# A change to a kernel

A Trainium2 kernel in raw Bass. Each change is traced through the code before it is run; then its result is given, and at the end why.

## The inputs

From the reference program:

~~~python
D_MODEL = 1024
BATCH = 1
SEQ = 256
DEPTH = 2
CHUNK = 64
Q_BLOCK = 128
MLA_HEADS = 8
MLA_NOPE = 64
MLA_ROPE = 32
MLA_V = 64
Q_LORA = 384
KV_LORA = 256
ROPE_THETA = 10000.0
SB_HEADS = 8
SB_DIM = 64
C_HEADS = 16
C_DIM = 64
LEFT_CHUNKS = 8
BAND = (LEFT_CHUNKS + 1) * CHUNK
REL_CLIP = 256
D_FF = -(-8 * D_MODEL // (3 * 256)) * 256
EVEN_IN = Q_LORA + KV_LORA + MLA_ROPE + 3 * SB_HEADS * SB_DIM
MIX_EVEN = MLA_HEADS * MLA_V + SB_HEADS * SB_DIM
MIX_ODD = C_HEADS * C_DIM
N_EVEN = (DEPTH + 1) // 2
N_ODD = DEPTH // 2
RMS_EPS = 1e-6
N_META = 16
HEAD_DIM = 64
A_Q_HEADS = D_MODEL // HEAD_DIM
A_KV_HEADS = A_Q_HEADS // 4
IDX_HEADS = 8
IDX_DIM = 64
B_HEADS = D_MODEL // HEAD_DIM
D_FF_2 = 4 * D_MODEL
BLOCK = 128
TOPK_MAX = 256
EPS = 1e-6
N_A = DEPTH // 2
N_B = DEPTH - N_A
A_Q_W = A_Q_HEADS * HEAD_DIM
A_KV_W = A_KV_HEADS * HEAD_DIM
IDX_Q_W = IDX_HEADS * IDX_DIM
A_IN_W = A_SPLITS[-1] + IDX_HEADS
B_W = B_HEADS * HEAD_DIM
KV_IN_W = 2 * B_W + B_HEADS
def setup_inputs(seed=0):
    out = dict(first_inputs(seed))
    for name, value in second_inputs(seed + 1).items():
        if name != "x":
            out[name + "_2"] = value
    return out
def setup_inputs(seed=0):
    import zlib
    import numpy as np
    out = dict(_drawn_inputs(seed))
    spreads = {}
    factors = {'ev_g_cq': 3.222,
     'ev_g_ckv': 2.731,
     'a_q_gain_2': 8.0,
     'a_k_gain_2': 8.0,
     'kv_norm_2': 8.0,
     'kv_k_gain_2': 8.0,
     'b_q_gain_2': 8.0}
    for name, (base, spread) in spreads.items():
        noise = np.random.default_rng([zlib.crc32(name.encode()), seed]).standard_normal(out[name].shape)
        drawn = base * np.exp(spread * noise) if base else spread * noise
        out[name] = __import__('jax').numpy.asarray(drawn.astype(out[name].dtype))
    for name, factor in factors.items():
        out[name] = (out[name] * factor).astype(out[name].dtype)
    return out
~~~

## The kernel

This version passes the check below. Parts that the changes do not touch are left out, as marked.

~~~python
import math
from contextlib import ExitStack
import concourse.bass as bass
import numpy as np
from concourse import mybir
ALU = mybir.AluOpType
ACT = mybir.ActivationFunctionType
AX = mybir.AxisListType
F32 = mybir.dt.float32
F32R = mybir.dt.float32r
BF16 = mybir.dt.bfloat16
P = 128
D = 1024
DC = D // P
META = 16
SEQ = 256
T = META + SEQ
# ... lines 18 to 21 left out
HD = 64
# ... lines 23 to 28 left out
NEG = -1e30
# ... lines 30 to 55 left out
MIX_AT = {u: START["mix"] + j for j, u in enumerate(MIX)}
# ... lines 57 to 61 left out
DSA = [("ki", 0)] + [("qi", j) for j in range(4)] + [("dk", j) for j in range(2)] + [("dv", j) for j in range(2)] + [
    ("dq", j) for j in range(8)]
GAINS = ["mix0", "ffn0", "mix1", "ffn1", "final", "attn0", "mlp0", "kvn", "attn1", "mlp1"]
GCOL = {name: DC * i for i, name in enumerate(GAINS)}
GCOL.update(cq=80, ckv=83, aq=85, ak=86, kk=87, bq=88, fb=89, aqt=90)
NG = 91
CONSTS = [("ident", 128), ("headones", 128), ("laterneg", 128), ("allneg", 128),
          ("rotm", 128), ("before", 256), ("causal", 128), ("cos", T), ("sin", T),
          ("cosm", SEQ), ("sinm", SEQ), ("latemask", 384), ("rep", 128), ("tailsel", 8)]
# ... lines 71 to 94 left out
        self.sem, self.done, self.it, self.per, self.here = sem, 0, None, 0, 0
    def enter(self, it, per):
        self.it, self.per, self.here = it, per, 0
# ... lines 98 to 100 left out
        self.it, self.per, self.here = None, 0, 0
# ... lines 102 to 107 left out
def program(nc, stream, xT, metaT, gains, consts, relh, decay, out):
    with ExitStack() as ctx:
        def sb(name, cols, dt=F32):
            return ctx.enter_context(nc.sbuf_tensor(name, [P, cols], dt))
        def sem(name):
            return ctx.enter_context(nc.semaphore(name))
# ... lines 114 to 130 left out
        bias = sb("bias_columns", 3)
# ... lines 132 to 136 left out
        wi = sb("wi", 30)
# ... lines 138 to 149 left out
        x2_t = area(V0 + T, 3 * T).rearrange("p (b t) -> p b t", b=3)
# ... lines 151 to 170 left out
        hqt = area(K0 + 2 * T, 16)
# ... lines 172 to 188 left out
        def const(name):
            a, b = CCOL[name]
            return c_t[:, a:b]
# ... lines 192 to 203 left out
        bank = [ctx.enter_context(nc.psum_tensor(f"bank{i}", [P, 512], F32)) for i in range(8)]
# ... lines 205 to 214 left out
            "two_gains_ready meta_hi meta_lo meta_squares x2_squares x2_acc")
        x2_factor, x2_mean, x2_log, x2_logs, x2_done = sems("x2_factor x2_mean x2_log x2_logs x2_done")
        e_ready, t_ready, a_hi, a_lo, a_sq = sems("e_ready t_ready a_hi a_lo a_sq")
        v_turned, v_stored, v_cleared = sems("v_turned v_stored v_cleared")
        late_meta = sem("late_meta")
        y_sq, y_stat, y_rstd, y_norm, y_cos, y_sin, y_turned, y_done = sems(
            "y_sq y_stat y_rstd y_norm y_cos y_sin y_turned y_done")
        y_swapped = sems("y_swapped0 y_swapped1 y_swapped2 y_swapped3")
        s_ready, s_max, p_exp, p_norm, pt_ready, pt_copied, o_ready, o_hi, o_lo = sems(
            "s_ready s_max p_exp p_norm pt_ready pt_copied o_ready o_hi o_lo")
        z_ready, z_log, z_split, z_masked, z_sum, z_arg, z_exp, z_w, z_o, z_ohi, z_olo = sems(
            "z_ready z_log z_split z_masked z_sum z_arg z_exp z_w z_o z_ohi z_olo")
        c_ready, c_stored, c_masked, meta_copied = sems("c_ready c_stored c_masked meta_copied")
        c_loaded = sems("c_loaded0 c_loaded1")
        rel_loaded = sems("rel_loaded0 rel_loaded1")
        lat_hi, lat_lo, lat_sq, lat_stat, lat_rstd, kr_rot, kr_done = sems(
            "lat_hi lat_lo lat_sq lat_stat lat_rstd kr_rot kr_done")
        m_cos, m_sin, m_qdone, m_turned, m_vstored, m_kdone = sems(
            "m_cos m_sin m_qdone m_turned m_vstored m_kdone")
        m_swapped = sems("m_swapped0 m_swapped1")
        ki_copied, wi_scaled, wi_turned, wi_done, ix_ready, ix_relu, ix_acc, ix_mask, ix_clear = sems(
            "ki_copied wi_scaled wi_turned wi_done ix_ready ix_relu ix_acc ix_mask ix_clear")
        f_exp, f_log = sems("f_exp f_log")
        q_tables, q_neg, q_eps = sems("q_tables q_neg q_eps")
        t_q, t_gather, t_s, t_row, t_max, t_exp, t_p, t_pt, t_pts, t_o, t_ohi, t_olo = sems(
            "t_q t_gather t_s t_row t_max t_exp t_p t_pt t_pts t_o t_ohi t_olo")
        dve_chain, act_chain = sems("dve_chain act_chain")
        FIRST, WHOLE = slice(META, T), slice(0, T)
        def width(cols):
            return cols.stop - cols.start
        def split_hi(act, n, w=UNIT):
            s = n.mod(RING)
            act.wait_ge(w_loaded[s], (n.div(RING) + 1).times(16).value())
            if (n + (1 - RING)).c > 0:
                act.wait_ge(w_used, (n + (1 - RING)).value())
            act.activation(whi[:, s, 0:w], raw[:, s, 0:w], ACT.Copy).then_inc(w_hi, 1)
        def split_lo(dve, n, w=UNIT):
            s = n.mod(RING)
            dve.wait_ge(w_hi, (n + 1).value())
            dve.tensor_tensor(wlo[:, s, 0:w], raw[:, s, 0:w], whi[:, s, 0:w].bitcast(F32),
                              ALU.subtract).then_inc(w_lo, 1)
        def unit_mm(pe, n, dst, xhi, xlo, cols, chunks=DC, at=0, first=True, last=True, x=None, used=True, inside=None):
            s = n.mod(RING)
            pe.wait_ge(w_lo, (n + 1).value())
            for i in range(chunks):
# ... lines 260 to 268 left out
                mm = pe.matmul(dst, lo, a, start=False, stop=last and i == chunks - 1)
            if used:
                mm.then_inc(w_used, 1)
        def chunks_mm(pe, n, dst, xhi, xlo, cols, chunks, ready, first, last, used):
            s = n % RING
            pe.wait_ge(w_lo, n + 1)
            for i in chunks:
# ... lines 276 to 280 left out
                mm = pe.matmul(dst, lo, a, start=False, stop=last and i == chunks[-1])
            if used:
                mm.then_inc(w_used, 1)
# ... lines 284 to 286 left out
        def meta_act(act, m):
# ... lines 288 to 290 left out
            act.activation(uhi[:, m, 0:META], x, ACT.Copy, scale=gain("attn0", m)).then_inc(meta_hi, 1)
# ... lines 292 to 299 left out
        def norm_act(act, k, m, cols, name):
# ... lines 301 to 306 left out
            act.activation(uhi[:, m, cols], h[:, m, cols], ACT.Copy, scale=u_gain(k, name, m)).then_inc(u_hi, 1)
# ... lines 308 to 310 left out
            if k == BETWEEN:
                act.activation(x2_sq[:, m, cols], h[:, m, cols], ACT.Square, scale=gain(name, m)).then_inc(x2_squares, 1)
# ... lines 313 to 348 left out
        def norm_rstd(act, link, k, cols):
# ... lines 350 to 352 left out
            act.activation(lg[:, cols], bank[STAT][:, 0:width(cols)], ACT.Ln, scale=1.0 / D, bias=bias[:, 0:1]).then_inc(link.sem, 1)
            act.wait_ge(link.sem, link.next())
            if k != BETWEEN:
                act.activation(rstd[:, 0, cols], lg[:, cols], ACT.Exp, scale=-0.5).then_inc(rstd_ready, 1)
                return
            act.activation(x2_t[:, 0, FIRST], lg[:, FIRST], ACT.Exp, scale=-1.0).then_inc(x2_factor, 1)
            act.activation(rstd[:, 1, FIRST], lg[:, FIRST], ACT.Exp, scale=-0.5).then_inc(x2_factor, 1)
            act.wait_ge(x2_mean, 2)
            act.activation(x2_t[:, 2, :], x2_t[:, 1, :], ACT.Ln, scale=1.0 / D, bias=bias[:, 0:1]).then_inc(x2_log, 1)
            act.wait_ge(x2_logs, 1)
            act.activation(rstd[:, 0, :], x2_t[:, 2, :], ACT.Exp, scale=-0.5).then_inc(rstd_ready, 1)
        def between_dve(dve):
# ... lines 365 to 369 left out
            dve.tensor_copy(x2_t[:, 1, 0:META], bank[5][:, 0:META]).then_inc(x2_mean, 1)
            dve.wait_ge(x2_factor, 1)
            dve.tensor_tensor(x2_t[:, 1, FIRST], bank[5][:, FIRST], x2_t[:, 0, FIRST], ALU.mult).then_inc(x2_mean, 1)
            dve.wait_ge(x2_log, 1)
            dve.tensor_tensor(x2_t[:, 2, FIRST], x2_t[:, 2, FIRST], lg[:, FIRST], ALU.add).then_inc(x2_logs, 1)
# ... lines 375 to 392 left out
        def resid_act(act, link, name, kc, cols, norm, gname, ahead=0):
# ... lines 394 to 435 left out
        def swiglu_act(act, link, name, cols):
            with act.Fori(0, FC1 // 2) as it:
                link.enter(it, 4)
                n0, b0 = At(START[name], it, 4), At(BSTART[name], it, 4)
                for j in range(2):
# ... lines 441 to 443 left out
                    act.activation(e, gate[:, j, cols], ACT.Exp, scale=-1.0).then_inc(link.sem, 1)
                    act.wait_ge(link.sem, link.next())
                    act.activation(e, e, ACT.Ln, bias=bias[:, 1:2]).then_inc(link.sem, 1)
                    act.wait_ge(link.sem, link.next())
                    act.activation(e, e, ACT.Exp, scale=-1.0).then_inc(e_ready, 1)
# ... lines 449 to 530 left out
        def proj_pe(pe, name, kind, cols, norm, sum_norm=None, meanwhile=(), done=0, end=True):
# ... lines 532 to 534 left out
            def body(g, k, it, trips):
                def turn(j):
# ... lines 537 to 542 left out
                    if ta is not None:
                        pe.transpose(dst[0:META, 256:384], vy[:, (j + VTURN[name]) % 4, ta:ta + META], const("ident"))
                    pe.transpose(dst[:, 0:128], vy[:, (j + VTURN[name]) % 4, t0:t0 + 128], const("ident"))
                    pe.transpose(dst[:, 128:256], vy[:, (j + VTURN[name]) % 4, t1:t1 + 128], const("ident")).then_inc(v_turned, 1)
                def stat(j):
# ... lines 548 to 551 left out
                    pe.matmul(bank[5 + j % 2][:, 0:n_cols], const("headones"), ysq[:, j % 2, cols],
# ... lines 553 to 576 left out
        def proj_act(act, link, name, kind, cols, between=None, end=True):
            n_cols = width(cols)
            def body(g, k, it, trips):
                def rms(j):
# ... lines 581 to 585 left out
                    act.activation(lg[:, cols], bank[5 + j % 2][:, 0:n_cols], ACT.Ln, scale=1.0 / HD, bias=bias[:, 0:1]).then_inc(link.sem, 1)
                    act.wait_ge(link.sem, link.next())
                    act.activation(hr[:, j % 2, cols], lg[:, cols], ACT.Exp, scale=-0.5).then_inc(y_rstd, 1)
# ... lines 589 to 613 left out
        def late_turn_pe(pe, name, j, b, y):
# ... lines 615 to 617 left out
            if ta is not None:
                pe.transpose(dst[0:META, 256:384], y[:, ta:ta + META], const("ident"))
            pe.transpose(dst[:, 0:128], y[:, t0:t0 + 128], const("ident"))
            pe.transpose(dst[:, 128:256], y[:, t1:t1 + 128], const("ident")).then_inc(v_turned, 1)
# ... lines 622 to 633 left out
        def proj_dve(dve, link, name, kind, cols, first=None, scale=1.0, gcol=None, norm=0, between=None):
# ... lines 635 to 637 left out
            def body(g, k, it, trips):
# ... lines 639 to 644 left out
                for j in range(k):
# ... lines 646 to 648 left out
                    if kind == "plain":
                        dve.scalar_tensor_tensor(out=chunk_at(first, g + j, cols), in0=src, scalar=scale, in1=rstd[:, 0, cols],
# ... lines 651 to 681 left out
        def turn_pe(pe, a, i):
# ... lines 683 to 686 left out
            idn = const("ident")
# ... lines 688 to 709 left out
        def scale_dve(dve, link, a, i):
# ... lines 711 to 713 left out
            for t, (c0, w) in enumerate(((0, a.w0), (a.w0, a.w1))):
# ... lines 715 to 750 left out
        def pair_scores_pe(pe, a, s):
# ... lines 752 to 755 left out
            for i in pair:
                pe.matmul(sc[i % 2][:, 0:a.w0], a.q(i)[:, 0:128], a.k(i)[:, 0:a.w0], start=True, stop=True,
                          skip_group_check=True)
            for i in pair:
                pe.matmul(sc[i % 2][:, a.w0:a.w0 + a.w1], a.q(i)[:, 128:256], a.k(i)[:, 0:a.w1], start=True, stop=True,
                          skip_group_check=True).then_inc(s_ready, 1)
        def pair_values_pe(pe, a, s):
# ... lines 763 to 767 left out
            if a.pre:
                pe.wait_ge(meta_copied, s + 1)
                for i in pair:
                    pe.matmul(dst[i % 2][:, 0:256], a.va(i), probTA[:, 256 * (i % 2):256 * (i % 2) + 256], start=True, stop=False,
                              skip_group_check=True)
            for i in pair:
                pe.matmul(dst[i % 2][:, 0:256], a.v(i, 0), a.pt[:, i % 2, 0:256], start=not a.pre, stop=False, skip_group_check=True)
            for i in pair:
                mm = pe.matmul(dst[i % 2][:, 128:256], a.v(i, 1), a.pt[:, i % 2, 256:384], start=False, stop=True,
                               skip_group_check=True)
            mm.then_inc(o_ready, 1)
# ... lines 779 to 781 left out
        def biased_max_dve(dve, a, i):
# ... lines 783 to 797 left out
            for t, (c0, w) in enumerate(((0, a.w0), (a.w0, a.w1))):
                more = score[t][:, 0:w] if a is dsa else add[:, c0:c0 + w]
                c = 4 * (i // 2) + 2 * t + i % 2
                dve.tensor_tensor_reduce(out=a.bufs[i % a.n][:, c0:c0 + w], in0=sc[:, c0:c0 + w], in1=more,
                                         scale=nhq[:, c:c + 1] if a is dsa else -1.0, scalar=-NEG, op0=ALU.add, op1=ALU.min,
                                         accum_out=a.nmx[:, i % a.n, t:t + 1]).then_inc(s_max, 1)
        def pair_biased_exp_act(act, a, s):
            for i in (2 * s, 2 * s + 1):
                act.wait_ge(s_max, 2 * (a.head0 + i + 1))
                for t, (c0, w) in enumerate(((0, a.w0), (a.w0, a.w1))):
                    p = a.bufs[i % a.n][:, c0:c0 + w]
                    act.activation(p, p, ACT.Exp, scale=-1.0, bias=a.nmx[:, i % a.n, t:t + 1],
# ... lines 810 to 829 left out
        def band_pe(pe):
# ... lines 831 to 835 left out
            def last_early_turn():
# ... lines 837 to 840 left out
                pe.transpose(dst[:, 0:128], yb[:, v % 4, META:META + 128], const("ident"))
                pe.transpose(dst[:, 128:256], yb[:, v % 4, META + 128:T], const("ident")).then_inc(v_turned, 1)
# ... lines 843 to 873 left out
            for j, c in enumerate((6, 7, 7)):
# ... lines 875 to 911 left out
        def band_dve(dve, link):
            a, n0, b0, last = band, START["bqk"], BSTART["bqk"], band.pairs - 1
            def unit(j, first, scale):
                dve.wait_ge(w_used, n0 + j + 1)
                dve.scalar_tensor_tensor(out=chunk_at(first, At(j // 2), FIRST), in0=bank[2 + (b0 + j) % 2][:, 0:SEQ], scalar=scale,
# ... lines 917 to 923 left out
            for s in range(a.pairs):
# ... lines 925 to 927 left out
                unit(2 * s, Q0, HD ** -0.5)
# ... lines 929 to 948 left out
        def fox_pe(pe):
# ... lines 950 to 967 left out
            def stat(j):
                cols = fox_cols(j)
                pe.wait_ge(y_sq, r0 + j + 1)
                pe.matmul(block_bank(fox_at(j))[:, 0:width(cols)], const("headones"), ysq[:, j % 2, cols],
                          start=True, stop=True).then_inc(y_stat, 1)
            def last_early_turn():
# ... lines 974 to 977 left out
                pe.transpose(bank[5][0:META, 256:384], y[:, 0:META], const("ident"))
                pe.transpose(bank[5][:, 0:128], y[:, META:META + 128], const("ident"))
                pe.transpose(bank[5][:, 128:256], y[:, META + 128:T], const("ident")).then_inc(v_turned, 1)
# ... lines 981 to 1018 left out
            for j, c in enumerate((6, 7, 7)):
# ... lines 1020 to 1022 left out
        def fox_act(act, link):
# ... lines 1024 to 1029 left out
            def rms(j):
# ... lines 1031 to 1035 left out
                act.activation(lg[:, cols], bank[2 + (b0 + fox_at(j)) % 2][:, 0:width(cols)], ACT.Ln, scale=1.0 / HD,
                               bias=bias[:, 0:1]).then_inc(link.sem, 1)
                act.wait_ge(link.sem, link.next())
                act.activation(hr[:, j % 2, cols], lg[:, cols], ACT.Exp, scale=-0.5).then_inc(y_rstd, 1)
# ... lines 1040 to 1147 left out
        def first_pe(pe):
# ... lines 1149 to 1156 left out
            for s, (a, k) in enumerate(((0, QC), (QC, KVC))):
                pe.wait_ge(lat_sq, a + k)
                for i in range(k):
                    mm = pe.matmul(bank[5 + s][:, 0:SEQ], ones[:, :], latsq[:, a + i, FIRST], start=i == 0, stop=i == k - 1)
                mm.then_inc(lat_stat, 1)
# ... lines 1162 to 1167 left out
        def mix_turn_pe(pe, p):
# ... lines 1169 to 1173 left out
            for t in range(2):
                for i in range(2):
                    c = 128 * t + 64 * i
                    mm = pe.transpose(bank[6][:, c:c + 64], mk[64:128, 2 * p + i, 128 * t:128 * t + 128],
                                      const("ident")[64:128, 64:128])
            mm.then_inc(m_turned, 1)
# ... lines 1180 to 1247 left out
        def first_act(act, link):
# ... lines 1249 to 1252 left out
            for m in range(DC):
# ... lines 1254 to 1259 left out
                act.activation(uhi[:, m, FIRST], h[:, m, FIRST], ACT.Copy, scale=gain("mix0", m)).then_inc(u_hi, 1)
# ... lines 1261 to 1268 left out
            for i in range(QC + KVC + 1):
                if i + AHEAD >= EARLY:
                    split_hi(act, At(i + AHEAD))
                if i < QC + KVC:
# ... lines 1273 to 1275 left out
                    act.activation(ahi[:, 16 + i, FIRST], lat[:, i, FIRST], ACT.Copy, scale=g).then_inc(lat_hi, 1)
            for s, w in enumerate((QL, KVL)):
# ... lines 1278 to 1281 left out
                act.activation(lg[:, FIRST], bank[5 + s][:, 0:SEQ], ACT.Ln, scale=1.0 / w, bias=bias[:, 0:1]).then_inc(link.sem, 1)
                act.wait_ge(link.sem, link.next())
                act.activation(rstd[:, 1 + s, FIRST], lg[:, FIRST], ACT.Exp, scale=-0.5).then_inc(lat_rstd, 1)
# ... lines 1285 to 1321 left out
        def first_dve(dve, link):
# ... lines 1323 to 1330 left out
            dve.tensor_scalar(gains8[:, 0:1], gain("aq"), HD ** -0.5, None, ALU.mult).then_inc(consts_cast, 1)
            dve.tensor_scalar(gains8[:, 1:2], gain("bq"), HD ** -0.5, None, ALU.mult).then_inc(consts_cast, 1)
            dve.tensor_scalar(gains8[:, 2:3], gain("aqt"), HD ** -0.5, None, ALU.mult).then_inc(consts_cast, 1)
# ... lines 1334 to 1348 left out
            dve.tensor_copy(rowsb[:, :], const("rep")).then_inc(consts_cast, 1)
# ... lines 1350 to 1358 left out
        def mix_dve(dve, link):
            def unit(kind, i):
# ... lines 1361 to 1369 left out
                else:
                    dst, scale = (sbq, HD ** -0.5) if kind == "q" else (sbk, 1.0)
                    dve.scalar_tensor_tensor(out=dst[:, i, FIRST], in0=src[:, 0:SEQ], scalar=scale, in1=rstd[:, 0, FIRST],
# ... lines 1373 to 1421 left out
        def stick_z_pe(pe, s):
# ... lines 1423 to 1429 left out
            for b in range(2):
                mm = pe.matmul(bank[2 + b][:, 256:384], k[b][:, 128:256], q[b][:, 128:256], start=True, stop=True)
            mm.then_inc(z_ready, 1)
        def stick_sums_pe(pe, s):
            pe.wait_ge(z_masked, 2 * (s + 1))
            pe.wait_ge(z_split, 4 * (s + 1))
            for b in range(2):
                dst, x = bank[2 + b], nlk[:, b, :]
                pe.matmul(dst[:, 0:256], const("laterneg"), x[:, 0:256], start=True, stop=False, skip_group_check=True)
                pe.matmul(dst[:, 128:256], const("allneg"), x[:, 256:384], start=False, stop=True, skip_group_check=True)
                mm = pe.matmul(dst[:, 256:384], const("laterneg"), x[:, 256:384], start=True, stop=True, skip_group_check=True)
            mm.then_inc(z_sum, 1)
        def stick_values_pe(pe, s):
            pe.wait_ge(z_w, 2 * (s + 1))
            for t, cols, w in ((0, slice(0, 256), slice(0, 256)), (1, slice(128, 256), slice(256, 384))):
                for b in range(2):
                    c = L0 + s * 256 + t * 128 + 64 * b
                    mm = pe.matmul(bank[2][64 * b:64 * b + 64, cols], scr[:, c:c + 64], zlog[:, b, w], start=t == 0, stop=t == 1,
                                   skip_group_check=True)
            mm.then_inc(z_o, 1)
        def stick_logs_act(act, link, s, b):
# ... lines 1451 to 1456 left out
            act.activation(z, z, ACT.Exp, scale=-1.0).then_inc(link.sem, 1)
            act.wait_ge(link.sem, link.next())
            act.activation(z, z, ACT.Ln, bias=bias[:, 1:2]).then_inc(z_log, 1)
        def stick_exp_act(act, s):
            for b in range(2):
                act.wait_ge(z_arg, 2 * s + b + 1)
                act.activation(zlog[:, b, :], ls[:, b, :], ACT.Exp).then_inc(z_exp, 1)
# ... lines 1464 to 1477 left out
            dve.tensor_tensor(x, x, const("before").rearrange("p (c n) -> p c n", n=P), ALU.mult).then_inc(z_masked, 1)
# ... lines 1479 to 1481 left out
                dve.tensor_tensor(ls[:, b, :], ls[:, b, :], bank[2 + b][:, 0:384], ALU.add).then_inc(z_arg, 1)
        def stick_weights_dve(dve, s):
            for b in range(2):
                dve.wait_ge(z_exp, 2 * s + b + 1)
                x = diagonals(zlog[:, b, :])
                dve.tensor_tensor(x, x, const("before").rearrange("p (c n) -> p c n", n=P), ALU.mult).then_inc(z_w, 1)
        def stick_out_dve(dve, s):
            dve.wait_ge(z_ohi, s + 1)
            dve.tensor_tensor(alo[:, 4 + s, FIRST], bank[2][:, 0:256], ahi[:, 4 + s, FIRST].bitcast(F32),
                              ALU.subtract).then_inc(z_olo, 1)
        ROPED = {"ki": 0, "qi": 1, "dk": 5, "dq": 7}
        def dsa_bank(i):
            return bank[(BSTART["ki"] + i) % 4 if i < 15 else i - 9]
        def dsa_slot(i):
            name, j = DSA[i]
            return yb[:, (3 + j if name == "dv" else ROPED[name] + j) % 4, :]
        def rms_of(i):
            name, j = DSA[i]
            return RFIRST[name] + j if name in RFIRST else None
# ... lines 1501 to 1506 stand in the diff
        def dsa_swap_sp(sp, i):
            name, j = DSA[i]
            o = rope_of(i)
            if name == "dk":
                sp.wait_ge(y_norm, rms_of(i) + 1)
                y = y2[:, rms_of(i) % 2, :]
            else:
                sp.wait_ge(evac, BSTART["ki"] + i + 1)
                y = dsa_slot(i)
            if o >= 4:
                sp.wait_ge(y_sin, o - 3)
            if name == "ki":
                sp.wait_ge(wi_scaled, 1)
                sp.dma_start(y[64:128, :], y[0:64, :]).then_inc(ki_copied, 16)
            for p in range(0, P, 32):
                q = (p ^ 32) % (64 if name == "ki" else P)
                sp.dma_start(yr[p:p + 32, o % 4, :], y[q:q + 32, :]).then_inc(y_swapped[o % 4], 16)
        def dsa_pe(pe):
            n0, b0 = START["ki"], BSTART["ki"]
            def unit(i):
                pe.wait_ge(evac, b0 + i - 3)
                if i >= 4:
                    name, j = DSA[i - 4]
                    if name in RFIRST:
                        pe.wait_ge(y_rstd, RFIRST[name] + j + 1)
# ... lines 1532 to 1538 stand in the diff
                if i == 0:
                    norm_pe(pe, BETWEEN, WHOLE)
            def first(i):
                name, j = DSA[i]
                if name == "dk":
                    pe.wait_ge(y_sq, rms_of(i) + 1)
                    pe.matmul(dsa_bank(i)[:, 0:T], const("headones"), ysq[:, rms_of(i) % 2, :], start=True, stop=True).then_inc(y_stat, 1)
# ... lines 1546 to 1554 stand in the diff
                    pe.wait_ge(evac, b0 + i + 1)
                    t0, t1, ta = VTILES["dv"]
                    y, out_v = dsa_slot(i), dsa_bank(i)
                    pe.transpose(out_v[0:META, 256:384], y[:, ta:ta + META], const("ident"))
                    pe.transpose(out_v[:, 0:128], y[:, t0:t0 + 128], const("ident"))
                    pe.transpose(out_v[:, 128:256], y[:, t1:t1 + 128], const("ident")).then_inc(v_turned, 1)
            def second(i):
                name, j = DSA[i]
                if name == "ki":
                    pe.wait_ge(wi_scaled, 1)
                    for t in range(3):
                        w = min(128, T - 128 * t)
# ... lines 1567 to 1575 stand in the diff
                if p > 0:
                    pe.wait_ge(ix_relu, 6 * p)
                q, k = ([half(q_all[:, c, :], i) for i in range(2)] for c in (p, 4))
                for i in range(2):
                    pe.matmul(bank[4 + i][:, 0:128], q[i][:, 0:128], k[i][:, 0:128], start=True, stop=True, skip_group_check=True)
                for i in range(2):
                    pe.matmul(bank[4 + i][:, 128:384], q[i][:, 128:256], k[i][:, 0:256], start=True, stop=True, skip_group_check=True)
                for i in range(2):
                    pe.matmul(bank[6 + i][0:META, 0:T], q[i][:, 256:T], k[i][:, 0:T], start=True, stop=True).then_inc(ix_ready, 1)
            a = dsa
            def scores(s):
                pe.wait_ge(y_turned, ROPED["dq"] + s + 1)
                if s == 0:
                    pe.wait_ge(y_rstd, RFIRST["dq"] + 5)
                pair_scores_pe(pe, a, s)
            for i in range(len(DSA)):
                unit(i)
                if i == len(DSA) - 1:
                    scores(0)
                if i >= 1:
# ... lines 1596 to 1634 left out
                part(j, (7,), last=True)
            for j in range(3, DC):
                if j > 3:
                    pe.wait_ge(evac, BSTART["out2"] + j - 3)
                unit_mm(pe, At(START["out2"] + j), bank[OUT_BANKS["out2"][j]][:, 0:T], ahi, alo, WHOLE)
        def dsa_act(act, link):
            n0, b0 = START["ki"], BSTART["ki"]
            def square(i):
                r = rms_of(i)
                act.wait_ge(evac, b0 + i + 1)
                if r - 1 > 0:
                    act.wait_ge(y_stat, r - 1)
                act.activation(ysq[:, r % 2, :], dsa_slot(i), ACT.Square).then_inc(y_sq, 1)
            def rms(i):
                r = rms_of(i)
                act.wait_ge(y_stat, r + 1)
                if DSA[i][0] == "dq":
                    c, st = hq[:, DSA[i][1], :], dsa_bank(i)
                    j = DSA[i][1]
                    for t in range(2):
# ... lines 1655 to 1666 stand in the diff
                    act.wait_ge(y_norm, r - 1)
                if r > 0:
                    act.wait_ge(y_rstd, r)
                act.activation(lg[:, :], dsa_bank(i)[:, 0:T], ACT.Ln, scale=1.0 / HD, bias=bias[:, 0:1]).then_inc(link.sem, 1)
                act.wait_ge(link.sem, link.next())
                act.activation(hr[:, r % 2, :], lg[:, :], ACT.Exp, scale=-0.5).then_inc(y_rstd, 1)
            def store(i):
                j = DSA[i][1]
                act.wait_ge(v_turned, VFIRST["dv"] + j + 1)
                act.activation(v_cols(At(j), 256, 128, META), dsa_bank(i)[0:META, 256:384], ACT.Copy).then_inc(link.sem, 1)
                act.wait_ge(link.sem, link.next())
                act.activation(v_cols(At(j), 0, 256, P), dsa_bank(i)[:, 0:256], ACT.Copy).then_inc(v_stored, 1)
            def index(p):
                for i in (2 * p, 2 * p + 1):
                    act.wait_ge(ix_ready, i + 1)
                    if i == 0:
                        act.wait_ge(ix_clear, 2)
                    if i > 1:
                        act.wait_ge(ix_acc, 2 * i - 1)
                    act.activation(relu_t[64:P, i % 2, 0:128], bank[4 + i % 2][64:P, 0:128], ACT.Relu).then_inc(ix_relu, 1)
                    act.activation(relu[:, i % 2, 128:384], bank[4 + i % 2][:, 128:384], ACT.Relu).then_inc(ix_relu, 1)
                    act.activation(relu_t[0:META, i % 2, :], bank[6 + i % 2][0:META, 0:T], ACT.Relu).then_inc(ix_relu, 1)
            def query(i):
                name, j = DSA[i]
                r = rope_of(i)
                act.wait_ge(w_used, n0 + i + 1)
                if j == 0:
                    act.wait_ge(evac, b0 + i)
                if r == 4 or r >= 11:
                    swapped(act, r - 4)
                    act.wait_ge(y_cos, r - 3)
                if name == "dq" and j < 2:
                    act.wait_ge(v_turned, VFIRST["dv"] + j + 1)
                if name == "dq" and 2 <= j < 4:
# ... lines 1701 to 1709 stand in the diff
                    query(i)
# ... lines 1711 to 1717 stand in the diff
                    rms(i - 1)
                if i >= 1 and DSA[i - 1][0] == "dv":
                    store(i - 1)
                if 4 <= i < 8:
                    index(i - 4)
            a = dsa
            pair_biased_exp_act(act, a, 0)
            rms(len(DSA) - 2)
            rms(len(DSA) - 1)
            for s in range(1, 10):
                if s < 8:
                    pair_biased_exp_act(act, a, s)
                if s == 5:
                    tail_exp_act(act, 1)
                if s in (4, 8):
                    tail_out_act(act, s // 5)
                if s >= 2:
                    out_hi(act, a, s - 2)
                if s <= 8:
# ... lines 1737 to 1743 left out
        def dsa_dve(dve, link):
            n0, b0 = START["ki"], BSTART["ki"]
            def unit(i):
                name, j = DSA[i]
                dve.wait_ge(w_used, n0 + i + 1)
                src, r = dsa_bank(i)[:, 0:T], rope_of(i)
# ... lines 1750 to 1764 left out
                dve.scalar_tensor_tensor(out=y2[:, r % 2, :], in0=dsa_slot(i), scalar=gain("ak"), in1=hr[:, r % 2, :],
                                         op0=ALU.mult, op1=ALU.mult).then_inc(y_norm, 1)
            def negated(i):
                j = DSA[i][1]
                dve.wait_ge(y_rstd, rms_of(i) + 1)
                dve.tensor_scalar(nhq[:, 4 * j:4 * j + 4], hq[:, j, 0:4], -1.0, None, ALU.mult).then_inc(q_neg, 1)
            def rotated(i):
                o = rope_of(i)
                swapped(dve, o)
                dve.tensor_tensor(dsa_rope(i), yr[:, o % 4, :], sing if DSA[i][0] == "dq" else const("sin"), ALU.mult).then_inc(y_sin, 1)
            def second(i):
                if rope_of(i) is not None:
                    rotated(i)
                if DSA[i][0] == "dq":
                    negated(i)
            def weights(i):
                if DSA[i][0] == "ki":
                    dve.wait_ge(wi_turned, 2)
                    k = 8 ** -0.5 * HD ** -0.5
# ... lines 1784 to 1791 stand in the diff
                    w0, w1 = wi[:, i:i + 1], wi[:, 8 + i:9 + i]
                    if i == 0:
                        dve.tensor_scalar(score[0][64:P, 0:128], relu_t[64:P, 0, 0:128], w0[64:P], None, ALU.mult).then_inc(ix_acc, 1)
                        dve.tensor_scalar(score[0][0:META], relu_t[0:META, 0, :], w0[0:META], None, ALU.mult).then_inc(ix_acc, 1)
                        dve.tensor_scalar(score[1], relu[:, 0, 128:384], w1, None, ALU.mult).then_inc(ix_acc, 1)
                    else:
                        for t, src, w in ((0, relu_t[:, i % 2, :], w0), (1, relu[:, i % 2, 128:384], w1)):
                            dve.wait_ge(ix_acc, 2 * i + t if i > 1 else 2 + t)
                            dve.scalar_tensor_tensor(out=score[t], in0=src, scalar=w, in1=score[t], op0=ALU.mult,
                                                     op1=ALU.add).then_inc(ix_acc, 1)
            dve.wait_ge(rstd_ready, BETWEEN + 1)
            dve.wait_ge(x2_factor, 2)
            for i in range(len(DSA)):
                if 5 <= i < 9:
                    if i == 5:
                        dve.wait_ge(ix_clear, 2)
                    index(i - 5)
                if DSA[i][0] not in ("qi", "dq"):
                    unit(i)
# ... lines 1811 to 1859 left out
        def dsa_pool(pool):
# ... lines 1861 to 1870 left out
            for o, i in enumerate(units):
# ... lines 1872 to 1906 left out
                dve.wait_ge(link.sem, link.next())
            else:
                dve.tensor_scalar(sc, sc, TAKEN * 0.9, NEG, ALU.is_gt, ALU.mult).then_inc(link.sem, 1)
                dve.wait_ge(link.sem, link.next())
                add_causal(dve, link, t)
                if t == 1:
                    dve.tensor_copy(best, sc[:, 0:8]).then_inc(ix_mask, 1)
                if t == 0:
                    dve.tensor_copy(tailmask[0:META, :], sc[0:META]).then_inc(ix_mask, 1)
                    dve.wait_ge(ix_mask, 1)
                    dve.tensor_copy(sc[0:64, 0:128], const("causal")[0:64, :]).then_inc(ix_mask, 1)
        tprob = area(E0 + 664, T)
        tprobT = area(S0 + 4 * T, 384)
        def tail_scores_pe(pe, t):
            s = bank[1]
            pe.wait_ge(t_q, t + 1)
            pe.wait_ge(t_gather, t + 1)
            if t:
                pe.wait_ge(t_olo, t)
# ... lines 1926 to 1932 stand in the diff
                          skip_group_check=True)
            pe.matmul(s[:, 0:T], repb, tailmask[0:META, :], start=False, stop=True, skip_group_check=True).then_inc(t_s, 1)
        def tail_turn_pe(pe, t):
            pt, idn = bank[1], const("ident")
            pe.wait_ge(t_p, t + 1)
            pe.transpose(pt[0:META, 256:384], tprob[:, 256:T], idn)
            pe.transpose(pt[:, 0:128], tprob[:, 0:128], idn)
            pe.transpose(pt[:, 128:256], tprob[:, 128:256], idn).then_inc(t_pt, 1)
        def tail_values_pe(pe, t):
            o = bank[1][:, 384:512]
            pe.wait_ge(t_pts, 2 * (t + 1))
            for tile, rows in ((0, P), (1, P), (2, META)):
                for b in range(2):
                    c = V0 + t * 384 + tile * 128 + 64 * b
                    mm = pe.matmul(o[64 * b:64 * b + 64, 0:64], scr[0:rows, c:c + 64],
                                   tprobT[0:rows, 128 * tile + 64 * b:128 * tile + 64 * b + 64],
                                   start=tile == 0, stop=tile == 2, skip_group_check=True)
            mm.then_inc(t_o, 1)
        def tail_exp_act(act, t):
            act.wait_ge(t_max, t + 1)
            if t > 0:
                act.wait_ge(t_pt, t)
            act.activation(tprob, bank[1][:, 0:T], ACT.Exp, bias=small[:, 60 + t:61 + t], scale=small[:, 22 + t:23 + t],
# ... lines 1956 to 1992 left out
        def forget_act(act, link, j):
# ... lines 1994 to 2002 left out
            act.activation(e, e, ACT.Exp, scale=-1.0).then_inc(link.sem, 1)
            act.wait_ge(link.sem, link.next())
            act.activation(e, e, ACT.Ln, bias=bias[0:16, 1:2]).then_inc(f_log, 1)
# ... lines 2006 to 2027 left out
        def second_u_act(act, m):
            act.activation(ahi[:, 8 + m, :], h[:, m, :], ACT.Copy, scale=gain("attn1", m)).then_inc(u2_hi, 1)
# ... lines 2030 to 2044 left out
        def _(sp):
# ... lines 2046 to 2067 left out
            for j, (kind, i) in enumerate(MIX):
# ... lines 2069 to 2173 left out
        def _(pool):
            pool.memset(bias[:, 0:1], EPS).then_inc(bias_set, 1)
            pool.memset(bias[:, 1:2], 1.0).then_inc(bias_set, 1)
            pool.memset(bias[:, 2:3], math.log(EPS)).then_inc(bias_set, 1)
# ... lines 2178 to 2203 left out
def blocks_of(w, first, last):
    units = []
    for c in range(first, last, P):
        for r in range(0, w.shape[0], UNIT):
            units.append(unit_of(w[r:r + UNIT], np.arange(c, c + P)))
    return units
def stream_of(a):
    w_in = a["ev_w_in"][0]
    o = QL + KVL + ROPE
    nb = 8 * HD
    s = blocks_of(w_in, 0, QL) + blocks_of(w_in, QL, QL + KVL)
    kr = unit_of(w_in, np.arange(QL + KVL, o)).reshape(P, DC, P)
# ... lines 2216 to 2220 left out
    for kind, first in (("q", o), ("k", o + nb)):
        for i, unit in enumerate(blocks_of(w_in, first, first + nb)):
            mix[kind, i] = unit
    uq, ukv = a["ev_w_uq"][0], a["ev_w_ukv"][0]
    for i in range(8):
        u = np.zeros((P, DC, P), uq.dtype)
        u[:, :QC] = unit_of(uq, np.arange(96 * i, 96 * i + 96)).reshape(P, DC, P)[:, :QC]
        u[:, QC:QC + KVC] = unit_of(ukv, np.arange(128 * i, 128 * i + 128)).reshape(P, DC, P)[:, :KVC]
# ... lines 2229 to 2242 left out
    two = np.arange(HD)
    paired = np.concatenate([HD * h + two for c in range(2) for r in range(4) for h in (8 * c + r, 8 * c + 4 + r)])
    s.append(unit_of(w, np.concatenate([qi + two, np.arange(ki, ki + 8)])))
# ... lines 2246 to 2249 left out
    s.append(unit_of(w, np.arange(2 * D, 2 * D + 16)))
# ... lines 2251 to 2257 left out
def gains_of(a):
    g = np.zeros((P, NG), np.float32)
    def put(name, v):
        v = np.asarray(v)
        g[:, GCOL[name]:GCOL[name] + v.size // P] = v.reshape(-1, P).T
    for name, v in (("mix0", a["g_mix"][0]), ("ffn0", a["g_ffn"][0]), ("mix1", a["g_mix"][1]), ("ffn1", a["g_ffn"][1]),
                    ("final", a["g_final"]), ("attn0", a["attn_norm_2"][0]), ("mlp0", a["mlp_norm_2"][0]), ("kvn", a["kv_norm_2"]),
                    ("attn1", a["attn_norm_2"][1]), ("mlp1", a["mlp_norm_2"][1]), ("cq", a["ev_g_cq"][0]), ("ckv", a["ev_g_ckv"][0])):
        put(name, v)
    for name, v in (("aq", a["a_q_gain_2"][0]), ("ak", a["a_k_gain_2"][0]), ("kk", a["kv_k_gain_2"]), ("bq", a["b_q_gain_2"][0])):
        put(name, np.concatenate([v, v]))
    put("aqt", np.tile(np.roll(np.asarray(a["a_q_gain_2"][0]), HD // 2), 2))
    g[0:16, GCOL["fb"]] = a["kv_f_bias_2"]
    return g
def constants():
    c = np.zeros((P, NCONST), np.float32)
    def put(name, v):
        v = np.asarray(v, np.float32)
        c[:v.shape[0], CCOL[name][0]:CCOL[name][0] + v.shape[1]] = v
    i, j = np.arange(P)[:, None], np.arange(P)[None, :]
    put("ident", i == j)
    put("headones", i // HD == j // HD)
    put("laterneg", -(i > j).astype(np.float32))
    put("allneg", -np.ones((P, P)))
    put("before", np.tile(i < j, (1, 2)))
    put("causal", np.where(j > i, NEG, 0.0))
    def exchange(first, dim):
        r = np.zeros((P, P), np.float32)
        for d in range(dim // 2):
            r[first + d + dim // 2, first + d] = r[first + d, first + d + dim // 2] = 1.0
        return r
    put("rotm", exchange(NOPE, ROPE))
    def tables(n, dim, inv):
        ang = np.arange(n, dtype=np.float32)[:, None] * inv[None, :]
        return np.cos(ang).T.astype(np.float32), np.sin(ang).T.astype(np.float32)
    e = np.arange(0, HD, 2, dtype=np.float32) / np.float32(HD)
    cos, sin = tables(T, HD, (np.float32(1.0) / (np.float32(10000.0) ** e)).astype(np.float32))
    put("cos", np.tile(cos, (4, 1)))
    sign = np.where(i % HD < HD // 2, -1.0, 1.0)
    put("sin", sign * np.tile(sin, (4, 1)))
    e = -np.arange(0, ROPE, 2, dtype=np.float32) / np.float32(ROPE)
    cos, sin = tables(SEQ, ROPE, (np.float32(10000.0) ** e).astype(np.float32))
    z = np.zeros((NOPE, SEQ), np.float32)
    put("cosm", np.concatenate([z, cos, cos]))
    put("sinm", np.concatenate([z, -sin, sin]))
    late = np.where((i < 64) & (j >= 64), NEG, 0.0)
    put("latemask", np.concatenate([late, np.zeros((P, P)), late], axis=1))
    r = np.arange(P)[:, None]
    put("tailsel", np.arange(8)[None, :] == 2 * (r % 64 // META) + r // 64)
    put("rep", (np.arange(P)[None, :] % META) == np.arange(META)[:, None])
    return c
def bias_tiles(rb):
    padded = np.concatenate([rb, np.full((rb.shape[0], 1), NEG, rb.dtype)], axis=1)
    q, k = np.arange(P)[:, None], np.arange(P)[None, :]
    near = np.where(k // 64 > q // 64, rb.shape[1], 256 + q - k)
    at = np.concatenate([near, 256 + P + q - k, near], axis=1)
    return np.ascontiguousarray(padded[:, at].reshape(8, 2, P, 3 * P).transpose(0, 2, 1, 3))
def kernel(**inputs):
    from concourse import bacc
    from concourse.bass_utils import run_bass_kernel_spmd
    a = {k: np.asarray(v) for k, v in inputs.items()}
    nc = bacc.Bacc("TRN2", target_bir_lowering=False, num_devices=1, dynamic_dma_scratch_size=1024)
    def chunked(x):
        return np.ascontiguousarray(x.T.reshape(DC, P, x.shape[0]).transpose(1, 0, 2))
    arrays = {
        "stream": stream_of(a), "xT": chunked(a["x"][0]), "metaT": chunked(a["meta_tokens_2"]),
        "gains": gains_of(a), "consts": constants(), "relh": bias_tiles(a["od_rel_bias"][0]),
    }
    aps = [nc.dram_tensor(n, v.shape, mybir.dt.from_np(v.dtype), kind="ExternalInput").ap() for n, v in arrays.items()]
    aps.append(nc.dram_tensor("decay", (16, T - P + T), F32, kind="Internal").ap())
    out = nc.dram_tensor("out", (P, DC, SEQ), F32, kind="ExternalOutput").ap()
    program(nc, *aps, out)
    r = run_bass_kernel_spmd(nc, [arrays], core_ids=[0])
    got = np.asarray(r.results[0]["out"])
    return np.ascontiguousarray(got.transpose(1, 0, 2).reshape(D, SEQ).T)[None]
~~~

## The check

Each version is built for the chip and then run in the instruction-level simulator with its race detector on. The run must end, and the outputs must be finite and agree with the reference within bounds. A version can fail by a data race, a semaphore race, a deadlock, NaN or inf, wrong values, a read of memory that it has not written, or a refusal by the build. The simulator fills memory that was never written with NaN and refuses most reads of bytes that still belong to an earlier tile.

## Change 1, to the kernel above

~~~diff
--- before.py
+++ after.py
@@ -1501,6 +1501,7 @@
         def rope_of(i):
             name, j = DSA[i]
             return ROPED[name] + j if name in ROPED else None
+        TOKENS = (0, 128, T - 128)
         SWAPS = 4 * 16
         def swapped(eng, o):
             eng.wait_ge(y_swapped[o % 4], SWAPS * (o // 4 + 1))
@@ -1532,7 +1533,7 @@
                     elif name == "dv":
                         pe.wait_ge(v_stored, VFIRST["dv"] + j + 1)
                     elif name == "ki":
-                        pe.wait_ge(wi_done, 4)
+                        pe.wait_ge(wi_done, 3)
                 if i == 15:
                     pe.wait_ge(ix_relu, 24)
                 unit_mm(pe, At(n0 + i), dsa_bank(i)[:, 0:T], uhi, ulo, WHOLE, x=u_chunk(BETWEEN) if i == 0 else None)
@@ -1546,9 +1547,8 @@
                 if name == "dq":
                     pe.wait_ge(y_sq, rms_of(i) + 1)
                     sq, st = ysq[:, rms_of(i) % 2, :], dsa_bank(i)
-                    for t in range(3):
-                        w = min(128, T - 128 * t)
-                        mm = pe.matmul(st[0:w, 288 + 2 * t:290 + 2 * t], sq[:, 128 * t:128 * t + w], const("headones")[:, 0:128:64],
+                    for t, c in enumerate(TOKENS):
+                        mm = pe.matmul(st[:, 288 + 2 * t:290 + 2 * t], sq[:, c:c + 128], const("headones")[:, 0:128:64],
                                        start=True, stop=True, skip_group_check=True)
                     mm.then_inc(y_stat, 1)
                 if name == "dv":
@@ -1567,9 +1567,8 @@
                         mm = pe.transpose(dsa_bank(i)[0:w, 8 * t:8 * t + 8], ysq[64:72, 0, 128 * t:128 * t + w], const("ident")[64:72, 64:72])
                     mm.then_inc(wi_turned, 1)
                     pe.wait_ge(wi_turned, 1)
-                    for t in range(3):
-                        w = min(128, T - 128 * t)
-                        mm = pe.transpose(dsa_bank(i)[0:w, 24 + t:25 + t], x2_t[0:1, 2, 128 * t:128 * t + w], const("ident")[0:1, 0:1])
+                    for t, c in enumerate(TOKENS):
+                        mm = pe.transpose(dsa_bank(i)[:, 24 + t:25 + t], x2_t[0:1, 2, c:c + 128], const("ident")[0:1, 0:1])
                     mm.then_inc(wi_turned, 1)
             def index(p):
                 pe.wait_ge(y_turned, p + 2)
@@ -1655,12 +1654,12 @@
                         act.activation(c[:, 2 * t:2 * t + 2], st[:, 288 + 2 * t:290 + 2 * t], ACT.Ln, scale=1.0 / HD,
                                        bias=wi[:, 27 + t:28 + t]).then_inc(link.sem, 1)
                         act.wait_ge(link.sem, link.next())
-                    act.activation(hqt[0:META, 2 * j:2 * j + 2], st[0:META, 292:294], ACT.Ln, scale=1.0 / HD,
-                                   bias=wi[0:META, 29:30]).then_inc(link.sem, 1)
+                    act.activation(hqt[:, 2 * j:2 * j + 2], st[:, 292:294], ACT.Ln, scale=1.0 / HD,
+                                   bias=wi[:, 29:30]).then_inc(link.sem, 1)
                     act.wait_ge(link.sem, link.next())
                     act.activation(c, c, ACT.Exp, scale=-0.5).then_inc(y_rstd, 1)
                     if j % 4 == 3:
-                        x = hqt[0:META, 2 * j - 6:2 * j + 2]
+                        x = hqt[:, 2 * j - 6:2 * j + 2]
                         act.activation(x, x, ACT.Exp, scale=-0.5).then_inc(t_q, 1)
                     return
                 if r - 1 > 0:
@@ -1701,9 +1700,8 @@
                     act.wait_ge(y_norm, RFIRST["dk"] + j - 1)
                 act.activation(dsa_slot(i), dsa_bank(i)[:, 0:T], ACT.Copy).then_inc(evac, 1)
             def epsilons():
-                act.wait_ge(wi_done, 4)
-                act.activation(wi[:, 27:29], wi[:, 24:26], ACT.Exp, bias=bias[:, 2:3]).then_inc(q_eps, 1)
-                act.activation(wi[0:META, 29:30], wi[0:META, 26:27], ACT.Exp, bias=bias[0:META, 2:3]).then_inc(q_eps, 1)
+                act.wait_ge(wi_done, 3)
+                act.activation(wi[:, 27:30], wi[:, 24:27], ACT.Exp, bias=bias[:, 2:3]).then_inc(q_eps, 1)
             for i in range(len(DSA)):
                 split_hi(act, At(n0 + i + AHEAD))
                 if DSA[i][0] in ("qi", "dq"):
@@ -1711,7 +1709,7 @@
                 if i == 5:
                     epsilons()
                 if DSA[i][0] == "dq" and DSA[i][1] == 0:
-                    act.wait_ge(q_eps, 2)
+                    act.wait_ge(q_eps, 1)
                 if rms_of(i) is not None:
                     square(i)
                 if 1 <= i < len(DSA) - 1 and rms_of(i - 1) is not None:
@@ -1784,8 +1782,7 @@
                     dve.tensor_scalar(wi[:, 0:16], dsa_bank(i)[:, 0:16], k, None, ALU.mult).then_inc(wi_done, 1)
                     dve.wait_ge(wi_done, 1)
                     dve.tensor_scalar(wi[0:META, 0:8], dsa_bank(i)[0:META, 16:24], k, None, ALU.mult).then_inc(wi_done, 1)
-                    dve.tensor_copy(wi[:, 24:26], dsa_bank(i)[:, 24:26]).then_inc(wi_done, 1)
-                    dve.tensor_copy(wi[0:META, 26:27], dsa_bank(i)[0:META, 26:27]).then_inc(wi_done, 1)
+                    dve.tensor_copy(wi[:, 24:27], dsa_bank(i)[:, 24:27]).then_inc(wi_done, 1)
             def index(p):
                 for i in (2 * p, 2 * p + 1):
                     dve.wait_ge(ix_relu, 3 * (i + 1))
@@ -1926,7 +1923,7 @@
             else:
                 pe.wait_ge(y_rstd, RFIRST["dq"] + 4)
             pe.wait_ge(ix_mask, 1)
-            pe.matmul(s[:, 272:280], const("rep")[0:META, :], hqt[0:META, 8 * t:8 * t + 8], start=True, stop=True, skip_group_check=True)
+            pe.matmul(s[:, 272:280], const("rep")[96:P, :], hqt[96:P, 8 * t:8 * t + 8], start=True, stop=True, skip_group_check=True)
             for b in range(2):
                 rows = slice(64 * b, 64 * b + 64)
                 pe.matmul(s[rows, 0:T], tailq[rows, 64 * t:64 * t + 64], k_all[rows, t, 0:T], start=True, stop=False,
~~~

### Trace

1. The diff, in order.
- `TOKENS = (0, 128, T - 128)` is a new name: (0, 128, 144), since T = 272.
- `dsa_pe.unit`: the wait on `wi_done` goes from 4 to 3.
- `first("dq")`: three statistic matmuls are now all 128 rows wide. The third reads `sq[:, 144:272]` and writes `st[:, 292:294]` on all partitions.
- `second("ki")`: the transposes of `x2_t[0:1, 2, c:c+128]` go into bank columns 24, 25 and 26 on all partitions.
- `rms("dq")`: `hqt`, `st[:, 292:294]` and `wi[:, 29:30]` go from rows 0:16 to all rows.
- `epsilons`: one activation on `wi[:, 24:27]` to `wi[:, 27:30]`, with one `q_eps` increment. The later wait goes from 2 to 1.
- `weights`: one copy of bank columns 24:27 into `wi[:, 24:27]`, so `wi_done` ends at 3.
- `tail_scores_pe`: the matmul into `s[:, 272:280]` takes `const("rep")[96:P, :]` and `hqt[96:P, 8t:8t+8]` in place of rows 0:16.

2. Ranges. The third window is columns 144..271, ending exactly at T for both `sq` and `x2_t[:, 2, :]`. Its partition r holds token 144 + r. Tokens 256..271, formerly on partitions 0..15, now sit on partitions 112..127; partitions 96..111 hold tokens 240..255. The final activation in `norm_rstd` reads all of `x2_t[:, 2, :]`, so row 0 is filled over all 272 columns.

3. `wi_done` by hand. Increments: `wi[:, 0:16]` gives 1, the vector engine waits for 1, `wi[0:META, 0:8]` gives 2, and the copy of 24:27 gives 3. Can a wait for 3 be met early? There are exactly three increments, so 3 needs all of them. The tensor engine waits for 3 at unit 4, before it overwrites the bank of unit 0. The scalar engine waits for 3 in `epsilons`. Neither printed wait asks for 4 any more, so these two have no hang.

4. Is every byte of the new copy written? Column 26 gets 128 rows from the third transpose, and `dve.wait_ge(wi_turned, 2)` stands before the reads. The transposes put x2 logs for tokens 0..127, 128..255 and 144..271 into columns 24, 25 and 26. The copy is three fp32 columns on 128 partitions, PSUM to SBUF, which VectorE may do. No unwritten row is left.

5. `q_eps`. The single activation reads columns 24:27 and writes 27:30. `wi` has 30 columns, so 29 is the last, and source and destination are disjoint. The wait before the first dq unit is for 1, matching the one increment. The old rows 16..127 of column 29 had no writer in the shown lines; now they have one before `rms` reads `wi[:, 29:30]`.

6. Statistic matmuls. `st` columns 288..293 take three pairs with `start=True`. Each start clears the has_written bits of the bank but not its data, per the Trainium skill's PSUM page, and none of the three accumulates. All 128 output rows of 292:294 are written before `y_stat` is raised on the last. Reading `st[:, 292:294]` on all rows is therefore of written data. Sum of squares times 1/HD plus a positive epsilon gives a finite Ln, and Exp with -0.5 gives a finite `hqt`.

7. `hqt` rows 16..127. The area is `area(K0 + 2 * T, 16)`, so the columns are the same as before. Whether another view uses those columns on the other partitions stands in left-out lines; nothing printed shows one. The wait before the tail matmul is `t_q` >= t + 1. `t_q` is raised by the activation at j = 3 and at j = 7, covering columns 0..7 and 8..15 on all partitions. The reader at 96:P gets completed data.

8. Legality of the last matmul. Both operands start at partition 96 with 32 rows, one of the permitted 32-aligned row tiles, and have equal contraction length. The output is 128 rows by 8 columns of bank 1. The form is sound, so the remaining question is the content.

9. What does `const("rep")[96:P, :]` hold? `constants()` begins with `c = np.zeros((P, NCONST), np.float32)`. `put` writes `c[:v.shape[0], ...]`. For rep, `v` is `(np.arange(P)[None, :] % META) == np.arange(META)[:, None]`, of shape (16, 128), so rows 0..15 are filled and rows 16..127 stay 0. The diff has no hunk in `constants()`. Row 112 would have to be 1 at columns 0, 16, 32 and so on to carry token 256; it is 0 everywhere.

10. Could another shown line fill those rows? `rowsb` is a copy of rep taken by the vector engine and does not write back to it. `CONSTS` gives rep 128 columns and every partition comes from the same array, so the rows are written zeros, not unwritten memory. Neither NaN fill nor an unwritten-read refusal arises here.

11. By hand for t = 0: `s[p, 272 + c]` = sum over r in 96..127 of rep[r, p] * hqt[r, c] = 0 for all p and c. Before, it was hqt[p % 16, c], about 1/rms of the tail query head. For t = 1 the result is again 0 in all 8 columns.

12. Consumer. The lines between this result and `small[:, 22 + t]` are left out. The `tailsel` table has a single 1 per row over 8 columns, which fits choosing one column of `s[:, 272:280]` as the row's query norm. `tail_exp_act` uses `scale=small[:, 22 + t:23 + t]`. A choice or sum from zeros gives scale 0, and even the mask's -1e30 times 0 is 0. The exponent becomes constant along a row, so attention is uniform over all 272 keys, causally barred ones among them. All terms are finite and the row sum is positive, so a normalisation by it is finite too.

13. Does that reach the output? The tail rows are queries 256..271 of T = META + 256, the last 16 real tokens, which stand in the final output. With `a_q_gain_2` and `a_k_gain_2` multiplied by 8, the proper softmax is sharp and a uniform one is far from it. The difference passes through the residual stream into 16 of 256 output rows.

14. Weighing. Semaphore counts, ranges and operand forms on the changed lines hold. The certain fault is the zero rows of rep used as the selector, met on every schedule at the first tail matmul. A race over the wider `hqt` is only a possibility in unseen lines. The expected failure is finite but wrong values in the last tokens.

Verdict before the run: it gives wrong values (chance of passing: 4 in 100).

### Result

The version failed with a data race.

~~~text
PsumBankConflict: PSUM bank conflict (core 0): PE WRITE(bank1) and the earlier PE WRITE(bank1) both use PSUM bank 1, partitions 0-31, and nothing orders them: the earlier instruction is PE instruction #5435 and engine PE is only synchronized with PE instructions through #5420. PSUM collision: two Tensor Engine matmuls from different row tiles (stationary operands at SBUF partitions 96 and 0, tiling mode 32x128) write the same PSUM bank quadrant (partitions 0-127 and 0-127) without ordering. The PE array runs different row tiles of one tiling mode concurrently; on trn2 this is NRT error 1004 (PSUM_COLLISION) at 4 or more fp32 columns per matmul and silently wrong sums at 1-2 columns.
Prior Instruction I-4824 :  PE Matmult wait:S[ix_mask]>=1 out=[dt.float32@bank1_set+272:[[512, 128], [1, 8]]] in=[dt.float32@scratch_set+1174688:[[12208, 32], [1, 8]], dt.float32@constants_set+252064:[[2600, 32], [1, 128]]] start_tensor_calc=True stop_tensor_calc=True tile_size=(32, 128) tile_position=(96, 0) 
Current Instruction I-4827 :  PE Matmult out=[dt.float32@bank1_set:[[512, 128], [1, 272]]] in=[dt.bfloat16@tailmask_set:[[272, 16], [1, 272]], dt.bfloat16@rowsb_set:[[128, 16], [1, 128]]] start_tensor_calc=False stop_tensor_calc=True tile_size=(32, 128) tile_position=(0, 0)  update:S[t_s]++1
~~~

## Trying a fix

The message names two TensorE writes to bank 1. I-4824, row tile 96, is the change's `const("rep")[96:P, :]` matmul into `s[:, 272:280]`; I-4827, row tile 0, is the `repb` matmul into `s[:, 0:T]`. Both use mode 32x128 and all partitions. PE is synchronized only through #5420, before #5435. Rows 0:16 formerly put both in one row tile, where queue order was enough; step 8 checked the operand form alone. The repair can make PE wait for the first matmul's completion, as `second("ki")` does with `wi_turned` between row tiles 64 and 0. Moving the operand back would lose the wide windows. Step 9's zero selector is also real: `rep` needs rows 112..127, while rows 0..15 likely still serve `repb`.

~~~diff
--- before.py
+++ after.py
@@ -236,5 +236,5 @@
             "ki_copied wi_scaled wi_turned wi_done ix_ready ix_relu ix_acc ix_mask ix_clear")
         f_exp, f_log = sems("f_exp f_log")
-        q_tables, q_neg, q_eps = sems("q_tables q_neg q_eps")
+        q_tables, q_neg, q_eps, t_pick = sems("q_tables q_neg q_eps t_pick")
         t_q, t_gather, t_s, t_row, t_max, t_exp, t_p, t_pt, t_pts, t_o, t_ohi, t_olo = sems(
             "t_q t_gather t_s t_row t_max t_exp t_p t_pt t_pts t_o t_ohi t_olo")
@@ -1924,5 +1924,7 @@
                 pe.wait_ge(y_rstd, RFIRST["dq"] + 4)
             pe.wait_ge(ix_mask, 1)
-            pe.matmul(s[:, 272:280], const("rep")[96:P, :], hqt[96:P, 8 * t:8 * t + 8], start=True, stop=True, skip_group_check=True)
+            pe.matmul(s[:, 272:280], const("rep")[96:P, :], hqt[96:P, 8 * t:8 * t + 8], start=True, stop=True,
+                      skip_group_check=True).then_inc(t_pick, 1)
+            pe.wait_ge(t_pick, t + 1)
             for b in range(2):
                 rows = slice(64 * b, 64 * b + 64)
@@ -2302,5 +2304,5 @@
     r = np.arange(P)[:, None]
     put("tailsel", np.arange(8)[None, :] == 2 * (r % 64 // META) + r // 64)
-    put("rep", (np.arange(P)[None, :] % META) == np.arange(META)[:, None])
+    put("rep", (j % META == i % META) & ((i < META) | (i >= P - META)))
     return c
 def bias_tiles(rb):
~~~

`t_pick` rises once per tail, so the waits for 1 and 2 follow the matmul itself and cannot deadlock; every later write of bank 1 comes after it. Rows 112..127 of `rep` now select tokens 256..271, and rows 96..111 add zero. Risks are one more semaphore, a left-out reader of `rep` or `rowsb` beyond row 15, and another use of the widened `hqt` columns. None is visible in print, so a pass is likely. Chance of passing: 85 in 100.

The patched version passed the check.

The run confirms that the patched kernel passes; it was not run on a chip. The patch cures the fault: its wait orders the first matmul before the `repb` matmul. The wait stands ahead of the two `tailq` matmuls, so it holds them back too, which the message did not ask for. No run tested the `rep` hunk alone. Moving the operand back would keep the wide windows but select tokens 144 to 159. A reader past row 15 is printed: `dve.tensor_copy(rowsb[:, :], const("rep"))`. The message prints the `repb` operand as 16 rows of `rowsb` at row tile 0, and the patch leaves rows 0..15 of `rep` as they were.

## Why change 1 failed

The Trainium skill's PSUM page gives the rule: different row tiles must not write one PSUM bank at the same time, and software must order them. Disjoint columns do not help. The hazard class is real on trn2; whether this pair overlaps on a chip is unclear, since two `tailq` matmuls with 64-row operands stand between.

The trace in hindsight. Step 8 went wrong. It named partition 96 as "one of the permitted 32-aligned row tiles" and ended "The form is sound, so the remaining question is the content". It checked that matmul by itself, not its row tile against the other writers of bank 1, although the matmul on `tailmask[0:META, :]` is printed a few lines below with no wait between. Step 14 sums up without that check and ranks the value fault first, though the race stops the run before any output is compared.

Steps 9 to 11 hold: `put("rep", ...)` filled only rows 0 to 15, so the new product is zero. That second fault is real in the code, but its effect was not run. The patched version does not have it: `(i < META) | (i >= P - META)` fills rows 112 to 127 too. The uniform softmax of step 12 rests on unprinted lines and is only likely.

To carry over. When a change gives a matmul another row tile or another PSUM bank, list every other TensorE write to the same PSUM bank quadrant and its row tile. A pair from different row tiles of one tiling mode that writes one such quadrant must be ordered by completion, through a wait already there, a new one or an explicit drain, or be given different banks, different quadrants or one row tile, even when the columns are disjoint.
